# A change to a kernel

A Trainium2 kernel in raw Bass. Each change is traced through the code before it is run; then its result is given, and at the end why.

## The inputs

From the reference program:

~~~python
D_MODEL = 1024
BATCH = 1
SEQ = 128
DEPTH = 2
DEC_BATCH = 1
DEC_SEQ = 512
PAST_LEN = 128
GRID_W = 64
N_HEADS = 16
N_KV_HEADS = 4
HEAD_DIM = D_MODEL // N_HEADS
AXIS_DIM = HEAD_DIM // 2
ROPE_THETA = 10000.0
Q_BLOCK = 128
N_ATTN_LAYERS = (DEPTH + 1) // 2
N_CONV_LAYERS = DEPTH // 2
CONV_W = 3
PEER_HEADS = 8
N_KEYS = 128
N_EXPERTS = N_KEYS * N_KEYS
D_KEY = 256
D_KEY_HALF = D_KEY // 2
PEER_TOPK = 16
TOK_BLOCK = 128
N_MOD = 6
EPS = 1e-6
kernel_name = "hybrid_dit_gqa_shortconv_peer_step"
_drawn_inputs = setup_inputs
def setup_inputs(seed: int = 0) -> dict:
    key = jax.random.key(seed)
    ks = jax.random.split(key, 24)
    f32 = jnp.float32
    D = D_MODEL
    nrm = lambda k, shape, s: jax.random.normal(k, shape, f32) * s
    qkv_cols = (N_HEADS + 2 * N_KV_HEADS) * HEAD_DIM
    return {
        "x_prompt": nrm(ks[0], (BATCH, SEQ, D), 1.0),
        "x_sample": nrm(ks[1], (DEC_BATCH, DEC_SEQ, D), 1.0),
        "cache_k": nrm(ks[2], (DEC_BATCH, N_ATTN_LAYERS, PAST_LEN, N_KV_HEADS, HEAD_DIM), 1.0),
        "cache_v": nrm(ks[3], (DEC_BATCH, N_ATTN_LAYERS, PAST_LEN, N_KV_HEADS, HEAD_DIM), 1.0),
        "c": nrm(ks[4], (DEC_BATCH, D), 1.0),
        "c_ctx": nrm(ks[5], (D,), 1.0),
        "w_ada": nrm(ks[6], (DEPTH, D, N_MOD * D), 0.5 * D ** -0.5),
        "b_ada": nrm(ks[7], (DEPTH, N_MOD * D), 0.02),
        "norm_mix": 1.0 + nrm(ks[8], (DEPTH, D), 0.02),
        "norm_ffn": 1.0 + nrm(ks[9], (DEPTH, D), 0.02),
        "norm_final": 1.0 + nrm(ks[10], (D,), 0.02),
        "w_qkv": nrm(ks[11], (N_ATTN_LAYERS, D, qkv_cols), D ** -0.5),
        "q_gain": 1.0 + nrm(ks[12], (N_ATTN_LAYERS, HEAD_DIM), 0.02),
        "k_gain": 1.0 + nrm(ks[13], (N_ATTN_LAYERS, HEAD_DIM), 0.02),
        "w_o": nrm(ks[14], (N_ATTN_LAYERS, N_HEADS * HEAD_DIM, D), (N_HEADS * HEAD_DIM) ** -0.5),
        "w_bcx": nrm(ks[15], (N_CONV_LAYERS, D, 3 * D), D ** -0.5),
        "conv_w": nrm(ks[16], (N_CONV_LAYERS, CONV_W, D), CONV_W ** -0.5),
        "conv_b": nrm(ks[17], (N_CONV_LAYERS, D), 0.02),
        "w_conv_out": nrm(ks[18], (N_CONV_LAYERS, D, D), D ** -0.5),
        "w_pq": nrm(ks[19], (DEPTH, D, PEER_HEADS * D_KEY), D ** -0.5),
        "sub_keys": nrm(ks[20], (DEPTH, PEER_HEADS, 2, N_KEYS, D_KEY_HALF), D_KEY_HALF ** -0.5),
        "u_exp": nrm(ks[21], (DEPTH, N_EXPERTS, D), D ** -0.5),
        "v_exp": nrm(ks[22], (DEPTH, N_EXPERTS, D), PEER_HEADS ** -0.5),
    }
def setup_inputs(seed=0):
    import zlib
    import numpy as np
    out = dict(_drawn_inputs(seed))
    spreads = {}
    factors = {'cache_k': 5.233,
     'cache_v': 4.45,
     'norm_mix': 2.99,
     'norm_ffn': 4.348,
     'norm_final': 8.329,
     'q_gain': 8.0,
     'k_gain': 2.833,
     'conv_b': 27.588}
    for name, (base, spread) in spreads.items():
        noise = np.random.default_rng([zlib.crc32(name.encode()), seed]).standard_normal(out[name].shape)
        drawn = base * np.exp(spread * noise) if base else spread * noise
        out[name] = __import__('jax').numpy.asarray(drawn.astype(out[name].dtype))
    for name, factor in factors.items():
        out[name] = (out[name] * factor).astype(out[name].dtype)
    return out
~~~

## The kernel

This version passes the check below. Parts that the changes do not touch are left out, as marked.

~~~python
import math
import numpy as np
import concourse.bass as bass
from concourse import mybir
P = 128
ALU = mybir.AluOpType
ACT = mybir.ActivationFunctionType
F32 = mybir.dt.float32
F32R = mybir.dt.float32r
U32 = mybir.dt.uint32
AX_X = mybir.AxisListType.X
D = 1024
DJ = D // P
NS = 512
NP = 128
NT = NS + NP
# ... lines 17 to 20 left out
PH, NKEY, TOPK = 8, 128, 16
# ... lines 22 to 41 left out
_raw = _split = _proj = 0
for _name, _n in STREAM:
    RAW_AT[_name], SPLIT_AT[_name], PROJ_AT[_name] = _raw, _split, _proj
    _raw += _n
    _split += 0 if _name.startswith("ada") else _n
    _proj += 0 if _name.startswith(("ada", "dense")) else _n
RING = 6
PAIRS = DEPTH * N_ADA // 2
PAIR_0 = N_FIRST // 2
QKV_PAIR = {k: (PAIR_0 + k - 2,) for k in range(2, N_QKV)}
WO_PAIR = {k: (PAIR_0 + 10 + 2 * k, PAIR_0 + 11 + 2 * k) for k in range(7)}
BCX_PAIR = {k: (PAIR_0 + 24 + k - 2,) for k in range(2, 18)}
PAIR_BANK = (7, 6)
SLOT_TILE = (0, TT - 1, 1, 2, 3)
ROUTE_STEPS = 26
ROUTE_SPAN = ((0, 1), (11, 28), (28, 45), (45, 68), (68, 91))
EXP_AT = {9: 0, 25: 1, 42: 2, 65: 3, 88: 4}
PICKS_AT = {12: 0, 46: 1, 69: 2, 92: 3}
def _spread(a, b, k):
    return [a + (b - a) * i // k for i in range(k)]
def tile_of(g):
    return (NG + 4 * g) // P
def token_of(g):
    return (NG + 4 * g) % P
QUAD_BLOCK = _spread(13, 45, (P - NG) // 4) + _spread(47, 70, 32) + _spread(70, 93, 32) + _spread(93, 119, 32)
QUADS_AT = [[g for g in range(NQ) if QUAD_BLOCK[g] == n] for n in range(NB_E)]
# ... lines 68 to 73 stand in the diff
                u_exp, v_exp, u_blocks, v_blocks, g_dram, ge_dram, x_dram, yT, k_new, v_new):
    off = [16512]
    def sb(name, shape, dt, at=None):
        size = int(np.prod(shape[1:])) * 4
        if at is None:
            at = off[0]
            off[0] += size
        return nc.alloc_sbuf_tensor_at(name, shape, dt, offset=at), at
    X, at_X = sb("X", [P, DJ, NT], F32)
    H, at_H = sb("H", [P, DJ, NT], F32)
    HH, at_HH = sb("HH", [P, DJ, NT], F32R)
    HL, _ = sb("HL", [P, DJ, NT], F32R)
    BIG, at_BIG = sb("BIG", [P, HC, NT], F32)
    RW, _ = sb("RW", [P, RAW, DJ, P], F32)
    SH, _ = sb("SH", [P, 2, DJ, P], F32R)
    SL, _ = sb("SL", [P, 2, DJ, P], F32R)
    SK, at_SK = sb("SK", [P, HC, NKEY], F32)
    CO, _ = sb("CO", [P, C_ALL], F32)
    CAND, at_CAND = sb("CAND", [P, PH, TOPK, TOPK], F32)
    WK, at_WK = sb("WK", [P, HC, NKEY], F32)
    HTOK, at_HTOK = sb("HTOK", [P, D], F32)
    ACC, _ = sb("ACC", [P, D], F32)
    small, _ = sb("small", [P, 768], F32)
    at_small = [off[0] - 3072]
    def tiny(name, n, dt=F32, shape=None):
        t, _ = sb(name, shape or [P, n], dt, at=at_small[0])
        at_small[0] += 32 * -(-n // 8)
        return t
    CS = tiny("CS", 16, shape=[P, DJ, 2])
    M = tiny("M", 192, shape=[P, DEPTH, N_ADA, 2])
    GS = tiny("GS", 64, shape=[P, DEPTH, 2, DJ, 2])
    BA = tiny("BA", 96, shape=[P, DEPTH, N_ADA])
    GN = tiny("GN", 40, shape=[P, 5, DJ])
    HG = tiny("HG", 10)
    CV = tiny("CV", 32, shape=[P, DJ, 4])
    EP = tiny("EP", 1)
    MX = tiny("MX", 2)
    NB = tiny("NB", 2)
    RS = tiny("RS", 2)
# ... lines 113 to 116 left out
    V16, _ = sb("V16", [P, HC, TOPK], F32)
    I16, _ = sb("I16", [P, HC, TOPK], U32)
    TS, _ = sb("TS", [P, PH, TOPK], F32)
    PO, _ = sb("PO", [P, PH, TOPK], U32)
    AB, _ = sb("AB", [P, 2, PICKS], U32)
    ABF, _ = sb("ABF", [P, 2, PICKS], F32)
    I12, _ = sb("I12", [P, 2, PICKS], F32)
    EI, _ = sb("EI", [P, NPICK], U32)
    G, _ = sb("G", [P, PH, TOPK], F32)
    AA, _ = sb("AA", [P, NPICK], F32)
    WW, _ = sb("WW", [P, NPICK], F32)
    MR, _ = sb("MR", [P, 2, 2 * P], F32)
    CS4, _ = sb("CS4", [P, DJ, 32], F32)
    AW = [sb(f"AW{k}", [P, 2, DJ, P], F32, at=at)[0] for k, at in enumerate((at_HTOK, at_SK))]
    QB, _ = sb("QB", [P, 2, NT], F32, at=at_CAND)
    SC, _ = sb("SC", [P, TT, HC, NKEY], F32, at=at_BIG)
    ROWS = [sb(f"ROWS{k}", [P, D], F32, at=at_BIG + k * D * 4 if k < 4 else at_SK + (k - 4) * D * 4)[0]
            for k in range(RING)]
    GT, _ = sb("GT", [P, 2, NKEY, TG], F32, at=at_X)
    OH, _ = sb("OH", [P, 2, 2, 4, P], F32, at=at_H)
    PK, _ = sb("PK", [P, 2, 3, P], F32, at=at_H + 8192)
    GE, _ = sb("GE", [P, 4, NS], F32, at=at_H + 8192 + 3072)
    EQ, _ = sb("EQ", [P, PICKS, TOPK], F32, at=at_WK)
    GB = [sb(f"GB{k}", [P, NTG, GROUP, TG], F32, at=at)[0] for k, at in enumerate((at_BIG + 16384, at_HH))]
    GL, _ = sb("GL", [P, 4, NS], F32, at=at_BIG + 32768)
    WH, _ = sb("WH", [P, 4, NS], F32R, at=at_CAND)
    WL, _ = sb("WL", [P, 4, NS], F32R, at=at_WK)
    SQ, _ = sb("SQ", [P, 2, NT], F32, at=at_H)
    RN, _ = sb("RN", [P, 2, NT], F32, at=at_H + 2 * NT * 4)
    TR, _ = sb("TR", [P, 2, NS], F32, at=at_H + 4 * NT * 4)
    PR = [sb(f"PR{k}", [P, 2, NT], F32, at=at_H + at * NT * 4)[0] for k, at in enumerate((1, 5))]
    PT, _ = sb("PT", [P, 2, NT], F32, at=at_H + 3 * NT * 4)
    KC, _ = sb("KC", [P, 2, P], F32, at=at_CAND)
    VC, _ = sb("VC", [P, 2 * P], F32, at=at_CAND + 1024)
    SQR, _ = sb("SQR", [P, 3, NT], F32, at=at_WK)
    HH2, _ = sb("HH2", [P, DJ, NT], F32R, at=at_BIG + DJ * NT * 4)
    HL2, _ = sb("HL2", [P, DJ, NT], F32R, at=at_H)
# ... lines 154 to 160 stand in the diff
        return PSf[:, par * 1024:par * 1024 + NT]
    def at_var(n):
        return 2048 if n % 2 else 0
    def ps_halves(par):
        return PS[:, 2 * par:2 * par + 2, 0:NT // 2]
    def halves(ap):
        return ap.rearrange("p (b n) -> p b n", b=2)
    PIECES = ((NS, NT, 0), (0, NT // 2, 1), (NT // 2, NS, 1))
# ... lines 169 to 174 stand in the diff
    SEL = CO[:, C_SEL:C_SEL + 2]
    FOLD = CO[:, C_SEL:C_SEL + NG]
    COS, SIN = CO[:, C_COS:C_COS + NS], CO[:, C_SIN:C_SIN + NS]
    sem = nc.alloc_semaphore
    x_in, small_in, const_in, cache_in = sem("x_in"), sem("small_in"), sem("const_in"), sem("cache_in")
    sk_in = sem("sk_in")
    raw_in = [sem(f"raw_in{k}") for k in range(RAW)]
    raw_used = sem("raw_used")
    hi_done = sem("hi_done")
    proj_done = sem("proj_done")
    evac_done = sem("evac_done")
    eps_done, cs_done, mod_done = sem("eps_done"), sem("cs_done"), sem("mod_done")
# ... lines 187 to 192 stand in the diff
        sem(n) for n in ("hsq_done", "hvar_done", "hrt_done", "hq_done", "hrot_done", "hrope_done"))
    score_done, nb_done, exp_done, p_done, pt_done, ptc_done, pv_done, o_done = (
        sem(n) for n in ("score_done", "nb_done", "exp_done", "p_done", "pt_done",
                         "ptc_done", "pv_done", "o_done"))
    oh_done = sem("oh_done")
    act_lo, conv_hi, conv_lo = sem("act_lo"), sem("conv_hi"), sem("conv_lo")
    vt_ps, vt_done = sem("vt_ps"), sem("vt_done")
    sc_ps, sc_done = sem("sc_ps"), sem("sc_done")
    x_saved, x_back = sem("x_saved"), sem("x_back")
    ht_ps = sem("ht_ps")
    sm_in, sm_out = sem("sm_in"), sem("sm_out")
    ei_done = sem("ei_done")
    few_in, rows_free = sem("few_in"), sem("rows_free")
    few_copied, few_ps, few_done = sem("few_copied"), sem("few_ps"), sem("few_done")
    fold_ready, folded = sem("fold_ready"), sem("folded")
    row_in = [sem(f"row_in{k}") for k in range(RING)]
    rows_asked = sem("rows_asked")
    row_used = sem("row_used")
    a_done, g_done, acc_done, yt_done, peer_done = (
        sem(n) for n in ("a_done", "g_done", "acc_done", "yt_done", "peer_done"))
    y_done, out_done = sem("y_done"), sem("out_done")
    pick_ready, pick_ps, pick_done = sem("pick_ready"), sem("pick_ps"), sem("pick_done")
    oh_eq, oh_ready = sem("oh_eq"), sem("oh_ready")
    gq_done = sem("gq_done")
    gt_done = sem("gt_done")
    gw_done = [sem(f"gw_done{k}") for k in range(2)]
# ... lines 219 to 236 left out
    def squares_of(n, j):
        return SQR[:, j % 3] if n else H[:, j]
# ... lines 239 to 241 left out
    def _(sp):
        sp.dma_start(CS[:], cond).then_inc(small_in, 16)
        sp.dma_start(BA[:], bada).then_inc(small_in, 16)
        sp.dma_start(GN[:], gains).then_inc(small_in, 16)
# ... lines 246 to 262 left out
        sp.dma_start(CO[:, 0:C_COS], consts[:, 0:C_COS]).then_inc(const_in, 16)
        sp.dma_start(X[:], xT).then_inc(x_in, 16)
        for c in range(RAW, N_FIRST):
            chunk(c)
        def save_x(l):
            sp.wait_ge(xn_done, (2 * l + 2) * DJ)
            sp.dma_start(x_dram, X[:]).then_inc(x_saved, 16)
        def experts(l):
# ... lines 271 to 311 left out
            for n in range(NB_E):
# ... lines 313 to 320 left out
                if n == NB_E - 16:
                    sp.dma_start(X[:], x_dram).then_inc(x_back, 16)
        for k in range(N_QKV):
            chunk(RAW_AT["qkv"] + k)
            if k == 3:
                sp.dma_start(CO[:, C_COS:], consts[:, C_COS:]).then_inc(axes_in, 16)
# ... lines 327 to 401 left out
    def _(pe):
        mm = nc.tensor.matmul
        def modulation(name, first=0, end=N_ADA):
            g0, n0 = RAW_AT[name] // RAW, 0
            def rows(i, h):
# ... lines 407 to 409 left out
                for j in range(DJ):
                    g = j % 4
                    last = mm(PSf[32 * g:32 * g + 32, 2560 + h * 1024:2816 + h * 1024].rearrange(
                        "p (k n) -> p k n", k=2), CS4[:, j], RW[:, 2 * h:2 * h + 2, j], start=(j < 4), stop=(j >= 4))
                last.then_inc(raw_used, 2)
            def turn(i, h):
                pe.wait_ge(row_copied, i * 2 + (n0 + h + 3))
                for k in range(2):
                    last = mm(PSf[:, bass.ds(i * (2 * RAW) + (6 * 512 + 4 * h + 2 * k), 2)],
                              MR[:, h, k * P:(k + 1) * P], SEL, start=True, stop=True)
                last.then_inc(row_turned, 1)
            i0, i1 = first // RAW, end // RAW
# ... lines 422 to 424 left out
            with pe.Fori(i0 + 1, i1) as i:
                rows(i, 0)
                turn(i - 1, 1)
                rows(i, 1)
                turn(i, 0)
            turn(i1 - 1, 1)
        def pair_rows(i, place=0):
            n, at = i - PAIR_0, PAIR_BANK[place] * 512
            pe.wait_ge(aw_in[n % 2], 16 * (n // 2 + 1))
            pe.wait_ge(row_copied, 2 + i - 1)
            for j in range(DJ):
                g = j % 4
                last = mm(PSf[32 * g:32 * g + 32, at:at + 256].rearrange("p (k n) -> p k n", k=2),
                          CS4[:, j], AW[n % 2][:, :, j], start=(j < 4), stop=(j >= 4))
            last.then_inc(aw_used, 1)
        def pair_turn(i, first):
            pe.wait_ge(row_copied, 2 + i + 1)
            for k in range(2):
                at = 3840 + 4 * (i - first) + 2 * k
                last = mm(PSf[:, at:at + 2], MR[:, i % 2, k * P:(k + 1) * P], SEL, start=True, stop=True)
            last.then_inc(row_turned, 1)
        def pairs_at(table, k):
            first = min(p for t in table.values() for p in t)
            for i in table.get(k - 1, ()):
                pair_turn(i, first)
            for place, i in enumerate(table.get(k, ())):
# ... lines 451 to 466 stand in the diff
                    st, sp_ = (j == 0 and n == 0), (j == DJ - 1 and n == 2)
                    for b in range(2):
                        last = mm(PS[:, 2 * (k % 2) + b, 0:NT // 2], w[:, k % 2, j],
                                  a[:, j, b * (NT // 2):(b + 1) * (NT // 2)], start=st, stop=sp_)
            return last
        def first_products(name, ready, base, hi=HH, lo=HL):
            for k in range(2):
                wait_chunk(PROJ_AT[name], RAW_AT[name], k)
            for j in range(DJ):
                pe.wait_ge(ready, base + j + 1)
                for k in range(2):
                    for n, (w, a) in enumerate(((SH, hi), (SH, lo), (SL, hi))):
                        st, sp_ = (j == 0 and n == 0), (j == DJ - 1 and n == 2)
                        for b in range(2):
                            last = mm(PS[:, 2 * k + b, 0:NT // 2], w[:, k, j],
                                      a[:, j, b * (NT // 2):(b + 1) * (NT // 2)], start=st, stop=sp_)
                    if j == DJ - 1:
                        last.then_inc(proj_done, 1)
        def wait_chunk(s, raw, k):
            pe.wait_ge(raw_used, raw + k + 1)
            pe.wait_ge(evac_done, s + k + 1)
        def project(name, first, n, hi=HH, lo=HL, norm=None, pairs={}):
            for k in range(first, n):
                if pairs:
                    pairs_at(pairs, k)
                wait_chunk(PROJ_AT[name], RAW_AT[name], k)
                chunk_product(k, hi, lo).then_inc(proj_done, 1)
                if norm is not None and k >= 2:
                    variance(norm, k - 2)
# ... lines 496 to 501 stand in the diff
        pe.wait_ge(const_in, 16)
        pe.wait_ge(cs_done, 1)
# ... lines 504 to 509 stand in the diff
            pe.wait_ge(hsq_done, c + 1)
            if c > 0:
                pe.wait_ge(hrt_done, c)
            for b in range(2):
                last = mm(PS[:, 4 + b, 0:NT // 2], HEADM, SQ[:, c % 2, b * (NT // 2):(b + 1) * (NT // 2)],
                          start=True, stop=True)
            last.then_inc(hvar_done, 1)
        def swap_axes(c):
            pe.wait_ge(hq_done, c + 1)
            if c > 0:
                pe.wait_ge(hrope_done, c)
            mm(PS[:, 6], SWAP, BIG[:, c, 0:NS], start=True, stop=True).then_inc(hrot_done, 1)
        def turn_values(m):
            pe.wait_ge(evac_done, 2 + 10 + m + 1)
            for t in range(TT):
                last = nc.tensor.transpose(PSf[:, m * 1024 + t * P:m * 1024 + (t + 1) * P],
                                           BIG[:, 12 + m, t * P:(t + 1) * P], ID)
            last.then_inc(vt_ps, 1)
        for k in range(1, N_QKV):
            if k > 1:
                pairs_at(QKV_PAIR, k)
                wait_chunk(PROJ_AT["qkv"], RAW_AT["qkv"], k)
                chunk_product(k).then_inc(proj_done, 1)
            if k < 11:
                head_mean(k - 1)
            if k >= 2:
# ... lines 536 to 541 left out
        def scores(n):
# ... lines 543 to 546 left out
            for at, key in keys:
                for half in range(2):
                    a, b = half * HD, (half + 1) * HD
                    o = half * 1024 + at
                    last = mm(PSf[:, o:o + key.shape[-1]], BIG[a:b, c, qt * P:(qt + 1) * P], key[a:b],
# ... lines 552 to 554 left out
        def turn(n, half):
# ... lines 556 to 558 left out
            for kt in range(key_tiles(n)):
                at = 2048 + half * 512 + kt * P if kt < 4 else 3072 + half * P
                last = nc.tensor.transpose(PSf[:, at:at + P], PR[n % 2][:, half, kt * P:(kt + 1) * P], ID)
            last.then_inc(pt_done, 1)
        def values(n):
# ... lines 564 to 568 left out
            for kt in range(k):
                for half in range(2):
# ... lines 571 to 577 left out
                    last = mm(PSf[a:b, 3584:3584 + P], val, PT[:, half, kt * P:(kt + 1) * P],
# ... lines 579 to 592 left out
        project("wo", 0, N_WO, norm=1, pairs=WO_PAIR)
        def project_scores(l, name):
            pe.wait_ge(sk_in, 16 * (l + 1))
            pe.wait_ge(mod_done, 3 + l)
            def scores_of(k):
# ... lines 598 to 600 left out
                for slot, t in enumerate(SLOT_TILE):
                    at = 2048 + par * 1024 + slot * P
                    last = mm(PSf[:, at:at + P], QB[:, par, t * P:(t + 1) * P], SK[:, k], start=True, stop=True)
# ... lines 604 to 611 left out
        def experts(l, name):
            project_scores(l, name)
            for j in range(DJ):
                last = nc.tensor.transpose(PSf[:, 1024 + j * P:1024 + (j + 1) * P], H[:, j, NS:NT], ID)
            pe.wait_ge(sc_done, 2 + l * HC + N_PQ - 1)
            last = mm(IOTA_PS, ID, IOTA, start=True, stop=True)
# ... lines 618 to 620 left out
            for j in range(DJ):
                last = mm(PSf[:, 3072 + j * P:3072 + (j + 1) * P], ACC[:, j * P:(j + 1) * P], ID, start=True, stop=True)
            last.then_inc(few_ps, 1)
            r0 = RAW_AT[f"dense{l}"]
            def picks(t):
# ... lines 626 to 628 left out
                for q, src in enumerate((I12[:, 0], I12[:, 1], G[:].rearrange("p h k -> p (h k)"))):
                    last = nc.tensor.transpose(PSf[:, 2560 + q * P:2560 + (q + 1) * P], src, ID)
                last.then_inc(pick_ps, 1)
            def quad(g):
# ... lines 633 to 635 left out
                for q in range(4):
                    at = 3072 + par * 512 + q * P
                    last = mm(PSf[:, at:at + P], OH[:, par, 0, q], OH[:, par, 1, q], start=True, stop=True)
                last.then_inc(gq_done, 1)
            def u_product(n):
                pe.wait_ge(raw_used, r0 + n + 1)
                pe.wait_ge(gelu_done, l * NB_E + n + 1)
                for j in range(DJ):
                    for q, (w, a) in enumerate(((SH, HH), (SH, HL), (SL, HH))):
                        last = mm(PS[:, n % 2, NG:NS], w[:, n % 2, j], a[:, j, NG:NS],
                                  start=(j == 0 and q == 0), stop=(j == DJ - 1 and q == 2))
                last.then_inc(a_prod, 1)
            def v_products(i):
                for k in range(4):
                    pe.wait_ge(raw_used, i * 4 + (r0 + NB_E + k + 1))
                    pe.wait_ge(wl_done, i * 4 + (l * NB_E + k + 1))
                    for dj in range(DJ):
                        for m, (w, a) in enumerate(((SH, WH), (SH, WL), (SL, WH))):
                            start = isinstance(i, int) and i == 0 and k == 0 and m == 0
                            stop = isinstance(i, int) and i > 0 and k == 3 and m == 2
                            last = mm(PS[:, dj, NG:NS], w[:, k % 2, dj], a[:, k, NG:NS], start=start, stop=stop)
                    last.then_inc(v_prod, 1)
            for n in range(NB_E):
                if n in PICKS_AT:
                    picks(PICKS_AT[n])
                u_product(n)
                for g in QUADS_AT[n]:
                    if g == 0:
                        pe.wait_ge(few_done, l + 1)
                    quad(g)
            pe.wait_ge(gelu_done, 2 + (l + 1) * NB_E)
            pe.wait_ge(gt_done, 2 + (l + 1) * NQ)
            pe.wait_ge(pick_done, 4 * (l + 1))
            v_products(0)
            with pe.Fori(1, NB_E // 4 - 1) as i:
                v_products(i)
            v_products(NB_E // 4 - 1)
            pe.wait_ge(fold_ready, l + 1)
            for dj in range(DJ):
                last = mm(PS[:, dj, 0:NG], HTOK[:, dj * P:(dj + 1) * P], FOLD, start=True, stop=True)
            last.then_inc(folded, 1)
            pe.wait_ge(acc_done, l + 1)
            pe.wait_ge(v_acc, l * DJ + 4)
            for j in range(DJ):
                last = nc.tensor.transpose(PSf[:, 1024 + j * P:1024 + (j + 1) * P], ACC[:, j * P:(j + 1) * P], ID)
            last.then_inc(yt_done, 1)
# ... lines 682 to 687 stand in the diff
        first_products("co", conv_lo, 0, HH2, HL2)
        project("co", 2, N_CO, HH2, HL2, norm=3)
        experts(1, "pq1")
    @block.scalar
    def _(act):
        def split_high(name, g, k, s):
            act.wait_ge(raw_in[k], g * 16 + 16)
            act.wait_ge(proj_done, s + 1)
            nc.scalar.copy(SH[:, k % 2], RW[:, k]).then_inc(hi_done, 1)
        def split_chunk(name, k):
            split_high(name, RAW_AT[name] // RAW + k // RAW, k % RAW, PROJ_AT[name] + k)
        def pairs_out(table, k):
            for place, i in enumerate(table.get(k, ())):
                at = PAIR_BANK[place] * 512
                act.wait_ge(aw_used, i - PAIR_0 + 1)
                act.wait_ge(row_turned, 2 + i - 1)
                nc.scalar.copy(MR[:, i % 2], PSf[:, at:at + 256]).then_inc(row_copied, 1)
        def square(n, j):
            if n > 0 and j > 2:
                act.wait_ge(var_done, NORM_STEPS[n] + j - 2)
            if n == 0:
                act.wait_ge(x_in, 16)
            elif n in (1, 3):
                act.wait_ge(evac_done, 2 + PROJ_AT["wo" if n == 1 else "co"] + j + 1)
            else:
                act.wait_ge(v_acc, (n // 2 - 1) * DJ + j + 1)
            w = NS if n in (2, 4) else NT
            nc.scalar.square(squares_of(n, j)[:, 0:w], X[:, j, 0:w]).then_inc(sq_done, 1)
        def square_prompt(n):
            act.wait_ge(peer_done, n // 2)
            nc.scalar.square(H[:, :, NS:NT], X[:, :, NS:NT]).then_inc(sq_done, 1)
        def load_root():
# ... lines 720 to 726 stand in the diff
                if k >= 1 and name == "wo":
                    pairs_out(WO_PAIR, k - 1)
                if k >= 2:
                    square(norm, k - 2)
            load_root()
            split_chunk(following, 0)
            square(norm, DJ - 2)
            split_chunk(following, 1)
            square(norm, DJ - 1)
            root(norm)
        def norm(n):
            if n < 4:
                act.wait_ge(mod_done, n + 1)
            for j in range(DJ):
                act.wait_ge(xn_done, n * DJ + j + 1)
                f = n % 2
                for s, (a, b) in enumerate(((NS, NT), (0, NS))):
                    nc.scalar.activation(H[:, j, a:b], H[:, j, a:b], ACT.Identity,
                                         scale=GS[:, n // 2, f, j, s:s + 1],
                                         bias=M[:, n // 2, 3 * f * DJ + j, s:s + 1])
                act.drain()
                nc.scalar.copy(HH[:, j], H[:, j]).then_inc(h_done, 1)
        def copy_rows(name, first=0, end=N_ADA):
            n0 = 0
            with act.Fori(first // RAW, end // RAW) as i:
                for h in range(2):
                    act.wait_ge(raw_used, i * RAW + (RAW_AT[name] + 2 * h + 2))
                    act.wait_ge(row_turned, i * 2 + (n0 + h + 1))
                    nc.scalar.copy(MR[:, h], PSf[:, 2560 + h * 1024:2816 + h * 1024]).then_inc(row_copied, 1)
# ... lines 756 to 766 left out
        norm(0)
# ... lines 768 to 775 left out
        def head_roots(c):
# ... lines 777 to 779 left out
            nc.scalar.activation(halves(RN[:, c % 2]), ps_halves(2), ACT.Sqrt, bias=EP[:]).then_inc(hrt_done, 1)
# ... lines 781 to 793 left out
        def out_high(n):
            c, qt = UNITS[n]
            act.wait_ge(pv_done, n + 1)
            nc.scalar.copy(HH[:, c, qt * P:(qt + 1) * P], PSf[:, 3584:3584 + P]).then_inc(o_done, 1)
        def turned(n):
            w = key_tiles(n) * P
            for half in range(2):
                act.wait_ge(pt_done, 2 * n + half + 1)
                nc.scalar.copy(PT[:, half, 0:min(w, NS)],
                               PSf[:, 2048 + half * 512:2048 + half * 512 + min(w, NS)]).then_inc(ptc_done, 1)
            if w > NS:
                nc.scalar.copy(PT[:, :, NS:NT], PSf[:, 3072:3072 + 2 * P].rearrange("p (h k) -> p h k", h=2)
                               ).then_inc(ptc_done, 1)
        for n in range(len(UNITS)):
            w = key_tiles(n) * P
            for half in range(2):
# ... lines 810 to 812 left out
                nc.scalar.activation(PR[n % 2][:, half, 0:w], PSf[:, half * 1024:half * 1024 + w], ACT.Exp,
                                     bias=NB[:, half:half + 1], accum_out=RS[:, half:half + 1]).then_inc(exp_done, 1)
# ... lines 815 to 822 left out
        def experts(l, name):
            norm(2 * l + 1)
            act.drain()
            nc.scalar.copy(ACC[:].rearrange("p (j g t) -> p j g t", g=GQ, t=NG),
                           H[:, :, 0:NG].unsqueeze(2).to_broadcast([P, DJ, GQ, NG])).then_inc(few_copied, 1)
            def scores_out(k):
                act.wait_ge(sc_ps, l * HC + k + 1)
                at = 2048 + (k % 2) * 1024
                nc.scalar.copy(SC[:, :, k], PSf[:, at:at + NT].rearrange("p (s n) -> p s n", n=NKEY)).then_inc(sc_done, 1)
# ... lines 832 to 852 left out
            def layout(g):
# ... lines 854 to 861 left out
                nc.scalar.copy(out, PSf[:, at:at + 512].rearrange("p (t i) -> p t i", t=4)).then_inc(gt_done, 1)
# ... lines 863 to 871 left out
            def picks_out(t):
                act.wait_ge(pick_ps, l * 4 + t + 1)
                nc.scalar.copy(PK[:, t % 2].rearrange("p q t -> p (q t)"), PSf[:, 2560:2560 + 3 * P]).then_inc(pick_done, 1)
# ... lines 875 to 889 left out
            nc.scalar.copy(HTOK[:], PSf[:, 3072:4096]).then_inc(few_done, 1)
# ... lines 891 to 922 left out
        norm(2)
# ... lines 924 to 930 left out
                conv_high(q // 3 - 1)
        split_chunk("co", 0)
        split_chunk("co", 1)
        conv_high(DJ - 1)
        residual("co", 3, "pq1")
        experts(1, "pq1")
        load_root()
        for j in range(DJ):
            square(4, j)
        square_prompt(4)
        root(4)
        for j in range(DJ):
            act.wait_ge(y_done, j + 1)
            act.dma_start(yT[:, j], H[:, j]).then_inc(out_done, 16)
        act.wait_ge(out_done, 32 + 16 * DJ)
    @block.vector
    def _(dve):
        v = nc.vector
        def modulation(pair, *parts):
            dve.wait_ge(row_turned, 2 + pair + 1)
            for l, c0, c1, at in parts:
                v.tensor_tensor(M[:, l, c0:c1], PSf[:, at:at + 2 * (c1 - c0)].rearrange("p (c s) -> p c s", s=2),
                                BA[:, l, c0:c1].unsqueeze(2).to_broadcast([P, c1 - c0, 2]), ALU.add)
            dve.drain()
        def gains_of(l, f):
            return v.scalar_tensor_tensor(GS[:, l, f], M[:, l, (3 * f + 1) * DJ:(3 * f + 2) * DJ], 1.0,
# ... lines 957 to 972 stand in the diff
                scaled(j)
            if n == 0:
                modulation(PAIR_0 - 1, (0, 0, N_FIRST, 3072))
                gains_of(0, 0).then_inc(mod_done, 1)
            for j in range(DJ):
                if j + first < DJ:
                    scaled(j + first)
                low(j)
        def queries_out(l, name):
            for k in range(N_PQ):
                dve.wait_ge(proj_done, PROJ_AT[name] + k + 3)
                if k > 1:
                    dve.wait_ge(sc_ps, l * HC + k - 1)
                v.tensor_copy(halves(QB[:, k % 2]), ps_halves(k % 2)).then_inc(evac_done, 1)
        def gate_scalar(i, k, l, s):
            return M[:, l].rearrange("p c s -> p (c s)")[:, bass.ds(i * (2 * RAW) + (2 * 2 * DJ + 2 * k + s), 1)]
        def residual_out(name, n):
            with dve.Fori(0, n // RAW) as i:
                for k in range(RAW):
                    dve.wait_ge(proj_done, i * RAW + (PROJ_AT[name] + k + 3))
                    for a, b, s in PIECES:
                        x = X[:, bass.ds(i * RAW + k, 1), a:b].rearrange("p o n -> p (o n)")
                        h = a // (NT // 2)
                        last = v.scalar_tensor_tensor(x, PS[:, 2 * (k % 2) + h, a - h * (NT // 2):b - h * (NT // 2)],
                                                      gate_scalar(i, k, int(name == "co"), s), x, ALU.mult, ALU.add)
                    last.then_inc(evac_done, 1)
        def top16(vals, idx, src, wk, n, at_once):
# ... lines 1000 to 1003 left out
            dve.drain()
# ... lines 1005 to 1009 left out
            dve.drain()
# ... lines 1011 to 1014 left out
            dve.drain()
# ... lines 1016 to 1019 left out
            dve.drain()
        def route_halves(n):
# ... lines 1022 to 1026 left out
            v.tensor_tensor(CAND[:], vv[:, :, 0].unsqueeze(3).to_broadcast([P, PH, TOPK, TOPK]),
                            vv[:, :, 1].unsqueeze(2).to_broadcast([P, PH, TOPK, TOPK]), ALU.add)
            dve.drain()
            yield
        def route(n, picks_before):
# ... lines 1032 to 1041 left out
            v.tensor_tensor(G[:], TS[:], TS[:, :, 0:1].to_broadcast([P, PH, TOPK]), ALU.subtract).then_inc(sm_in, 1)
            dve.drain()
            v.tensor_copy(ABF[:], AB[:])
            dve.drain()
            yield
            fi = IF.rearrange("p (h c) k -> p h c k", c=2)
            for c in range(2):
                v.tensor_tensor(EQ[:], ABF[:, c].unsqueeze(2).to_broadcast([P, PICKS, TOPK]),
                                J16.unsqueeze(1).to_broadcast([P, PICKS, TOPK]), ALU.is_equal)
                dve.drain()
                yield
                e4 = EQ[:].rearrange("p (h k) j -> p h k j", k=TOPK)
                v.tensor_tensor(e4, e4, fi[:, :, c].unsqueeze(2).to_broadcast([P, PH, TOPK, TOPK]), ALU.mult)
                dve.drain()
                yield
                v.tensor_reduce(I12[:, c], EQ[:], AX_X, ALU.add)
                dve.drain()
                yield
            if n % TT < 2:
                last = v.scalar_tensor_tensor(EI[:, 0:PICKS], I12[:, 0], float(NKEY), I12[:, 1], ALU.mult, ALU.add)
# ... lines 1062 to 1065 left out
            dve.drain()
            v.reciprocal(Z[:], Z[:])
            dve.drain()
            v.tensor_tensor(G[:], G[:], Z[:].unsqueeze(2).to_broadcast([P, PH, TOPK]), ALU.mult)
        def experts(l):
            def one_hots(g):
# ... lines 1072 to 1075 left out
                v.tensor_tensor(OH[:, par], IOTA_PS.unsqueeze(1).unsqueeze(1).to_broadcast(shape),
                                pk[:, 0:2, t:t + 4].unsqueeze(3).to_broadcast(shape), ALU.is_equal).then_inc(oh_eq, 1)
            def wait_row(n):
                dve.wait_ge(row_in[n % RING], 16 * (n // RING + 1))
            def u_pick(s):
# ... lines 1081 to 1084 left out
                v.tensor_tensor_reduce(ROWS[n % RING][:], ROWS[n % RING][:], HTOK[:] if s < PG else HTOK_PS,
                                       1.0, 0.0, ALU.mult, ALU.add, AA[:, c:c + 1]).then_inc(row_used, 1)
            def v_pick(s):
                n, c, acc = (l * 2 + 1) * NPICK + s, (s + PICKS) % NPICK, HTOK if s < PG else ACC
                wait_row(n)
                v.scalar_tensor_tensor(acc[:], ROWS[n % RING][:], AA[:, c:c + 1], acc[:],
                                       ALU.mult, ALU.add).then_inc(row_used, 1)
            def route_slot(slot):
# ... lines 1093 to 1096 left out
                dve.drain()
                if slot == 1:
                    v.tensor_copy(WW[:, 0:PICKS], G[:].rearrange("p h k -> p (h k)"))
                    dve.drain()
                else:
                    dve.drain().then_inc(pick_ready, 1)
# ... lines 1103 to 1117 left out
            dve.drain().then_inc(a_done, 1)
            def weight(n):
# ... lines 1120 to 1123 left out
                v.tensor_tensor(w, w, GB[gb % 2][:, :, n % GROUP], ALU.mult).then_inc(w_done, 1)
# ... lines 1125 to 1134 left out
            for n in range(NB_E):
                if n + 2 < NB_E:
                    weight(n + 2)
                if n == 1:
# ... lines 1139 to 1141 left out
                    v.tensor_tensor(AA[:], AA[:], WW[:], ALU.mult)
                for s in range(NPICK):
                    if VPICK_AT[s] == n:
                        dve.drain()
                        v_pick(s)
                        if s == PG - 1:
                            dve.drain().then_inc(fold_ready, 1)
                if n + 2 < NB_E:
                    weight_low(n + 2)
            dve.drain().then_inc(acc_done, 1)
            dve.wait_ge(folded, l + 1)
            dve.wait_ge(x_back, 16 * (l + 1))
            for dj in range(DJ):
                x = X[:, dj, 0:NS]
                v.scalar_tensor_tensor(x, PS[:, dj], M[:, l, 5 * DJ + dj, 1:2], x, ALU.mult, ALU.add).then_inc(v_acc, 1)
            dve.wait_ge(yt_done, l + 1)
            for j in range(DJ):
                x = X[:, j, NS:NT]
                last = v.scalar_tensor_tensor(x, PSf[:, 1024 + j * P:1024 + (j + 1) * P],
                                              M[:, l, 5 * DJ + j, 0:1], x, ALU.mult, ALU.add)
# ... lines 1162 to 1168 left out
        dve.drain()
        v.memset(EP[:], EPS).then_inc(eps_done, 1)
        dve.wait_ge(small_in, 16 * 5)
        v.tensor_scalar(HG[:, 0:8], HG[:, 0:8], HD ** -0.5, None, ALU.mult)
        norm(0)
        def head_rope(c):
            dve.wait_ge(hrot_done, c + 1)
            v.tensor_tensor(TR[:, c % 2], PS[:, 6], SIN, ALU.mult)
            v.tensor_tensor(BIG[:, c, 0:NS], BIG[:, c, 0:NS], COS, ALU.mult)
            dve.drain()
            v.tensor_tensor(BIG[:, c, 0:NS], BIG[:, c, 0:NS], TR[:, c % 2], ALU.add).then_inc(hrope_done, 1)
        def head_scale(c):
            dve.wait_ge(hrt_done, c + 1)
            v.reciprocal(RN[:, c % 2], RN[:, c % 2])
            dve.drain()
            v.scalar_tensor_tensor(BIG[:, c], BIG[:, c], HG[:, c:c + 1], RN[:, c % 2],
                                   ALU.mult, ALU.mult).then_inc(hq_done, 1)
        for k in range(N_QKV):
            dve.wait_ge(proj_done, PROJ_AT["qkv"] + k + 3)
            to = k if k < 10 else k + 2
            v.tensor_copy(halves(BIG[:, to]), ps_halves(k % 2)).then_inc(evac_done, 1)
# ... lines 1190 to 1196 left out
        dve.drain().then_inc(mod_done, 1)
# ... lines 1198 to 1200 left out
        def out_low(n):
# ... lines 1202 to 1204 left out
            v.tensor_tensor(HL[:, c, at], PSf[:, 3584:3584 + P], HH[:, c, at].bitcast(F32),
                            ALU.subtract).then_inc(oh_done, 1)
        for n in range(len(UNITS)):
            w = key_tiles(n) * P
            for half in range(2):
                dve.wait_ge(score_done, 2 * n + half + 1)
                v.reduce_max(MX[:, half:half + 1], PSf[:, half * 1024:half * 1024 + w], AX_X)
                dve.drain()
                v.tensor_scalar(NB[:, half:half + 1], MX[:, half:half + 1], -1.0, None, ALU.mult).then_inc(nb_done, 1)
            for half in range(2):
                dve.wait_ge(exp_done, 2 * n + half + 1)
                v.reciprocal(RI[:, half:half + 1], RS[:, half:half + 1])
                dve.drain()
                pr = PR[n % 2][:, half, 0:w]
                v.tensor_scalar(pr, pr, RI[:, half:half + 1], None,
                                ALU.mult).then_inc(p_done, 1)
# ... lines 1221 to 1224 left out
        dve.drain().then_inc(act_lo, 1)
# ... lines 1226 to 1229 left out
        norm(1)
# ... lines 1231 to 1233 left out
        norm(2)
# ... lines 1235 to 1237 left out
        for q in range(N_BCX):
            j, part = q // 3, q % 3
            dve.wait_ge(proj_done, PROJ_AT["bcx"] + q + 3)
            ps = ps_halves(q % 2)
            if part == 0:
                v.tensor_copy(halves(GC[:]), ps).then_inc(evac_done, 1)
                dve.drain()
            elif part == 1:
                v.tensor_tensor(halves(UU[:]), halves(GC[:]), ps, ALU.mult).then_inc(evac_done, 1)
                dve.drain()
                v.tensor_scalar(CC[:], UU[:], CV[:, j, 1:2], CV[:, j, 3:4], ALU.mult, ALU.add)
                dve.drain()
                for a, b in ((0, NS), (NS, NT)):
                    v.scalar_tensor_tensor(CC[:, a + 1:b], UU[:, a:b - 1], CV[:, j, 0:1], CC[:, a + 1:b], ALU.mult, ALU.add)
                dve.drain()
                for a, b in ((0, NS), (NS, NT)):
                    v.scalar_tensor_tensor(CC[:, a:b - 1], UU[:, a + 1:b], CV[:, j, 2:3], CC[:, a:b - 1], ALU.mult, ALU.add)
                dve.drain()
                if j > 0:
                    conv_low(j - 1)
            else:
                v.tensor_tensor(halves(BIG[:, j]), halves(CC[:]), ps, ALU.mult).then_inc(evac_done, 1)
                dve.drain()
        conv_low(DJ - 1)
        modulation(PAIRS - 1, (1, 16, 48, 3840))
        gains_of(1, 1).then_inc(mod_done, 1)
        residual_out("co", N_CO)
        norm(3)
        queries_out(1, "pq1")
        experts(1)
        norm(4)
    block_cm.__exit__(None, None, None)
def _constants():
    c = np.zeros((P, C_ALL), np.float32)
    p = np.arange(P)
    c[:, C_MEAN:C_MEAN + P] = 1.0 / D
    c[:, C_HEAD:C_HEAD + P] = (p[:, None] // HD == p[None, :] // HD) / np.float32(HD)
    c[:, C_SWAP:C_SWAP + P] = p[:, None] == (p[None, :] ^ 16)
    c[:, C_ID:C_ID + P] = np.eye(P)
    c[:, C_IOTA:C_IOTA + NKEY] = np.arange(NKEY)
    for s in range(32):
        c[:, C_SEL + s] = p % 32 == s
    axis = HD // 2
    inv = (np.float32(10000.0) ** (-np.arange(0, axis, 2, dtype=np.float32) / np.float32(axis))).astype(np.float32)
    t = np.arange(NS)
    place = np.where((p % HD < axis)[:, None], (t // GRID_W)[None, :], (t % GRID_W)[None, :]).astype(np.float32)
    ang = (place * inv[p % 16][:, None]).astype(np.float32)
    c[:, C_COS:C_COS + NS] = np.cos(ang)
    c[:, C_SIN:C_SIN + NS] = np.sin(ang) * np.where(p % 32 < 16, -1.0, 1.0)[:, None]
    return c
def kernel(x_prompt, x_sample, cache_k, cache_v, c, c_ctx, w_ada, b_ada, norm_mix, norm_ffn, norm_final,
           w_qkv, q_gain, k_gain, w_o, w_bcx, conv_w, conv_b, w_conv_out, w_pq, sub_keys, u_exp, v_exp):
    import concourse.bacc as _bacc
    from concourse.bass_utils import run_bass_kernel_spmd as _run
    def cols(w):
        return np.ascontiguousarray(w.reshape(DJ, P, -1, P).transpose(2, 1, 0, 3))
    a = {k: np.asarray(v) for k, v in locals().items() if isinstance(v, (np.ndarray,)) or hasattr(v, "__array__")}
    heads = [(j // 4) * 8 + half * 4 + j % 4 for j in range(8) for half in range(2)]
    wqkv = a["w_qkv"][0]
    wq = wqkv[:, :HEADS * HD].reshape(D, HEADS, HD)[:, heads].reshape(D, D)
    wo = a["w_o"][0].reshape(HEADS, HD, D)[heads].reshape(D, D)
    bcx = cols(a["w_bcx"][0]).reshape(3, DJ, P, DJ, P)
    bcx = bcx[[1, 2, 0]].transpose(1, 0, 2, 3, 4).reshape(N_BCX, P, DJ, P)
    ada = np.concatenate([cols(a["w_ada"][0]), cols(a["w_ada"][1])])
    stream = np.concatenate([
        ada[:N_FIRST], cols(wq), cols(wqkv[:, HEADS * HD:]), cols(wo), cols(a["w_pq"][0]),
        bcx, cols(a["w_conv_out"][0]), cols(a["w_pq"][1])])
    x = np.concatenate([a["x_sample"][0], a["x_prompt"][0]])
    by_chunk = lambda m: np.ascontiguousarray(m.reshape(m.shape[:-1] + (DJ, P)))
    ins = {
        "xT": np.ascontiguousarray(x.reshape(NT, DJ, P).transpose(2, 1, 0)),
        "cond": np.ascontiguousarray(np.stack([a["c_ctx"], a["c"][0]]).reshape(2, DJ, P).transpose(2, 1, 0)),
# ... lines 1310 to 1325 left out
    outs = {"yT": (P, DJ, NT), "k_new": (P, 2, NP), "v_new": (P, 2, NP)}
# ... lines 1327 to 1336 left out
    y = r["yT"].transpose(2, 1, 0).reshape(NT, D)
    k = r["k_new"].transpose(2, 1, 0).reshape(1, 1, NP, KVH, HD)
    v = r["v_new"].reshape(1, 1, NP, KVH, HD)
    return (np.ascontiguousarray(y[NS:])[None], np.ascontiguousarray(y[:NS])[None],
            np.ascontiguousarray(k), np.ascontiguousarray(v))
~~~

## The check

Each version is built for the chip and then run in the instruction-level simulator with its race detector on. The run must end, and the outputs must be finite and agree with the reference within bounds. A version can fail by a data race, a semaphore race, a deadlock, NaN or inf, wrong values, a read of memory that it has not written, or a refusal by the build. The simulator fills memory that was never written with NaN and refuses most reads of bytes that still belong to an earlier tile. The race detector takes semaphore waits and drains, with what follows from them, as order. Queue order serves between TensorE's matmuls and transposes, except in the row-tile case below; on another engine it does not order a compute instruction's write after an earlier compute instruction's read, whatever the distance. It also counts as data races, when nothing orders them, two engines on one PSUM bank and 32-partition quadrant, reads included; two matmuls from different row tiles of one tiling mode into one bank and quadrant; and two Pool instructions in which different Q7 cores both read or both write the same 16 partitions, the cores being counted from each operand's start partition. A wait on an engine's compute instruction covers its earlier compute instructions. Most reads of SBUF or PSUM bytes last written under another tensor's name are refused, padding included.

## Change 1, to the kernel above

~~~diff
--- before.py
+++ after.py
@@ -68,6 +68,7 @@
 PICK_AT = (_spread(20, 28, 9) + _spread(28, 45, 21) + _spread(45, 68, 36) + _spread(68, 91, 36)
            + _spread(91, 127, NPICK - 102))
 VPICK_AT = _spread(2, NB_E, NPICK)
+SPREAD = D / 32.0
 C_MEAN, C_HEAD, C_SWAP, C_ID, C_IOTA, C_SEL, C_COS, C_SIN = 0, 128, 256, 384, 512, 640, 672, 1184
 C_ALL = 1696
 def hybrid_step(nc, xT, cond, consts, wstream, wpairs, bada, gains, hgain, convp, kcache, vcache, subk,
@@ -154,7 +155,7 @@
     GC, _ = sb("GC", [P, NT], F32, at=at_WK)
     UU, _ = sb("UU", [P, NT], F32, at=at_WK + 2560)
     CC, _ = sb("CC", [P, NT], F32, at=at_CAND)
-    RR, _ = sb("RR", [P, NT], F32, at=at_CAND + 2560)
+    SV, _ = sb("SV", [P, NT // 4], F32, at=at_CAND + 2560)
     PS = nc.alloc_psum_tensor("PS", [P, 8, 512], F32)
     PSf = PS[:].rearrange("p b n -> p (b n)")
     def ps_pair(par):
@@ -169,6 +170,8 @@
     MEAN, HEADM, SWAP, ID = (CO[:, c:c + P] for c in (C_MEAN, C_HEAD, C_SWAP, C_ID))
     IOTA = CO[:, C_IOTA:C_IOTA + NKEY]
     HTOK_PS = PSf[:, 1024:2048]
+    def rr_ps(n):
+        return ps_halves(2 if n else 1)
     IOTA_PS = PSf[:, 2048:2048 + NKEY]
     J16 = IOTA_PS[:, 0:TOPK]
     IF = PSf[:, 2176:2176 + HC * TOPK].rearrange("p (i k) -> p i k", k=TOPK)
@@ -187,6 +190,7 @@
     row_copied, row_turned = sem("row_copied"), sem("row_turned")
     axes_in = sem("axes_in")
     aw_in, aw_used = [sem(f"aw_in{k}") for k in range(2)], sem("aw_used")
+    ri_done, rr_done = sem("ri_done"), sem("rr_done")
     sq_done, var_done, rt_done, xn_done = sem("sq_done"), sem("var_done"), sem("rt_done"), sem("xn_done")
     h_done, hl_done = sem("h_done"), sem("hl_done")
     hsq_done, hvar_done, hrt_done, hq_done, hrot_done, hrope_done = (
@@ -451,16 +455,25 @@
                 pair_rows(i, place)
         def variance(n, j):
             pe.wait_ge(sq_done, NORM_STEPS[n] + j + 1)
-            at, sq = at_var(n), squares_of(n, j)
-            last = mm(PSf[:, at:at + NS], MEAN, sq[:, 0:NS], start=(j == 0), stop=(j == DJ - 1))
-            if n not in (2, 4):
-                last = mm(PSf[:, at + NS:at + NT], MEAN, sq[:, NS:NT], start=(j == 0), stop=(j == DJ - 1))
+            at, sq, w = at_var(n), squares_of(n, j), NT // 4
+            for g in range(4):
+                end = min((g + 1) * w, NS if n in (2, 4) else NT)
+                last = mm(PSf[32 * g:32 * g + 32, at:at + end - g * w], MEAN[:, 0:32], sq[:, g * w:end],
+                          start=(j == 0), stop=(j == DJ - 1))
             last.then_inc(var_done, 1)
         def variance_prompt(n):
             pe.wait_ge(sq_done, NORM_STEPS[n + 1])
+            w = NT // 4
             for j in range(DJ):
-                last = mm(PSf[:, NS:NT], MEAN, H[:, j, NS:NT], start=(j == 0), stop=(j == DJ - 1))
+                last = mm(PSf[96:128, w - NP:w], MEAN[:, 0:32], H[:, j, NS:NT], start=(j == 0), stop=(j == DJ - 1))
             last.then_inc(var_done, 1)
+        def spread_roots(n):
+            pe.wait_ge(ri_done, n + 1)
+            w, out = NT // 4, rr_ps(n)
+            for g in range(4):
+                last = mm(out[:, g // 2, (g % 2) * w:(g % 2 + 1) * w], MEAN[32 * g:32 * g + 32], SV[32 * g:32 * g + 32],
+                          start=True, stop=True)
+            last.then_inc(rr_done, 1)
         def chunk_product(k, hi=HH, lo=HL):
             for j in range(DJ):
                 for n, (w, a) in enumerate(((SH, hi), (SH, lo), (SL, hi))):
@@ -496,6 +509,7 @@
             if norm is not None:
                 variance(norm, DJ - 2)
                 variance(norm, DJ - 1)
+                spread_roots(norm)
         pe.sem_inc(proj_done, 2)
         pe.sem_inc(gq_done, 2)
         pe.sem_inc(row_turned, 2)
@@ -504,6 +518,7 @@
         modulation("ada", 0, 8)
         for j in range(DJ):
             variance(0, j)
+        spread_roots(0)
         modulation("ada", 8, N_FIRST)
         first_products("qkv", hl_done, 0)
         def head_mean(c):
@@ -682,6 +697,7 @@
             for j in range(DJ):
                 variance(2 * l + 2, j)
             variance_prompt(2 * l + 2)
+            spread_roots(2 * l + 2)
         experts(0, "pq")
         first_products("bcx", hl_done, 2 * DJ)
         project("bcx", 2, N_BCX, pairs=BCX_PAIR)
@@ -720,7 +736,7 @@
             nc.scalar.activation(TW[:], EP[:], ACT.Sqrt)
         def root(n):
             act.wait_ge(var_done, NORM_STEPS[n + 1])
-            nc.scalar.activation(RR[:], PSf[:, at_var(n):at_var(n) + NT], ACT.Sqrt, bias=EP[:]).then_inc(rt_done, 1)
+            nc.scalar.activation(SV[:], PSf[:, at_var(n):at_var(n) + NT // 4], ACT.Sqrt, bias=EP[:]).then_inc(rt_done, 1)
         def residual(name, norm, following):
             for k in range(2 if name == "co" else 0, DJ):
                 split_chunk(name, k)
@@ -957,16 +973,19 @@
                                           GN[:, 2 * l + f].unsqueeze(2).to_broadcast([P, DJ, 2]), ALU.add, ALU.mult)
         def norm(n):
             dve.wait_ge(rt_done, n + 1)
-            v.reciprocal(RR[:], RR[:])
-            dve.drain()
+            v.reciprocal(SV[:], SV[:]).then_inc(ri_done, 1)
+            dve.wait_ge(rr_done, n + 1)
             def scaled(j):
-                v.tensor_tensor(H[:, j], X[:, j], RR[:], ALU.mult).then_inc(xn_done, 1)
+                v.scalar_tensor_tensor(halves(H[:, j]), rr_ps(n), SPREAD, halves(X[:, j]), ALU.mult, ALU.mult).then_inc(xn_done, 1)
             def low(j):
                 dve.wait_ge(h_done, n * DJ + j + 1)
                 v.tensor_tensor(HL[:, j], H[:, j], HH[:, j].bitcast(F32), ALU.subtract).then_inc(hl_done, 1)
             if n == 4:
+                v.tensor_scalar(GN[:, 4], GN[:, 4], SPREAD, None, ALU.mult)
+                dve.drain()
                 for j in range(DJ):
-                    v.scalar_tensor_tensor(H[:, j], X[:, j], GN[:, 4, j:j + 1], RR[:], ALU.mult, ALU.mult).then_inc(y_done, 1)
+                    v.scalar_tensor_tensor(halves(H[:, j]), rr_ps(4), GN[:, 4, j:j + 1], halves(X[:, j]),
+                                           ALU.mult, ALU.mult).then_inc(y_done, 1)
                 return
             first = DJ if n == 0 else 2
             for j in range(first):
~~~

### Trace

1. The diff, hunk by hunk.
- `SPREAD = D / 32.0`, which is 32.
- `RR` [P, 640] becomes `SV` [P, 160] at `at_CAND + 2560`.
- `rr_ps(n)`: `ps_halves(1)` for n = 0 (banks 2, 3), else `ps_halves(2)` (banks 4, 5), columns 0:320 of each.
- New semaphores `ri_done`, `rr_done`.
- `variance`: four matmuls per j, each into PSUM quadrant g, with `MEAN[:, 0:32]`. `variance_prompt`: quadrant 3, columns 32:160. New `spread_roots`.
- `spread_roots` is called after the variances in `project`, after `variance(0, j)`, and after `variance_prompt`.
- `root` reads 160 PSUM columns and writes `SV`.
- DVE `norm`: reciprocal of `SV`, wait on `rr_done`, `scaled` reads PSUM; for n = 4 `GN[:, 4]` is scaled by `SPREAD`.

2. Shapes in `variance`, w = 160. `at_var(n)` is 2048 (bank 4) for odd n and 0 (bank 0) for even n. For n = 0, 1, 3: g = 0 takes tokens 0:160, g = 1 160:320, g = 2 320:480, g = 3 480:640, each written to partitions 32g:32g+32, columns at:at+160. For n = 2, 4: g = 3 has end = min(640, 512) = 512, so tokens 480:512 go to columns 0:32. The stationary operand is K = 128, M = 32, starting at SBUF partition 0, so all four are column tiles of one row position. Do the four open groups in one bank disturb each other? The Trainium skill, page "PSUM — Partial Sum Buffer", states that `first_mm` clears bits per bank and written quadrants, and that groups in different quadrants of one bank are independent. Each g owns one quadrant, so the sums stand.

3. `variance_prompt` writes `PSf[96:128, 32:160]` with `start=(j == 0)`. Its first matmul clears the bits of bank 0, quadrant 3, after the last `variance(n, 7)` in PE program order. The data in columns 0:32 stays and no later matmul adds to it. Tokens 512:640 land in columns 32:160, which matches 480 + 32 = 512. `root` waits `var_done >= NORM_STEPS[n + 1]`, and the count of increments per call is unchanged (one per `variance`, one per `variance_prompt`). All 128 × 160 values that `root` reads are written.

4. Arithmetic of `spread_roots`. `MEAN[32g:32g+32]` is [32, 128] of 1/1024; `SV[32g:32g+32]` is [32, 160] with identical rows r. The product is 32 · r / 1024 = r / 32 on all 128 partitions, and `SPREAD` = 32 restores r. Token placement: g = 0 to half 0 columns 0:160, g = 1 to half 0 columns 160:320, g = 2 to half 1 columns 0:160, g = 3 to half 1 columns 160:320, which is tokens 0..640 in the order of `halves(X[:, j])`. For n = 4 `GN[:, 4]` is scaled once, with `dve.drain()` before its use as pointer scalar. Values are right if the instructions are ordered.

5. Row tiles in `spread_roots`. Both operands of matmul g start at SBUF partition 32g with K = 32, so the four matmuls are row tiles 0, 32, 64, 96 of one tiling mode (32 rows, 128 columns). The output is `out[:, g // 2, (g % 2) * w:(g % 2 + 1) * w]`, all 128 partitions. For n = 0:
- g = 0: row tile 0, bank 2, columns 0:160, quadrants 0 to 3.
- g = 1: row tile 32, bank 2, columns 160:320, quadrants 0 to 3.
- g = 2: row tile 64, bank 3, columns 0:160.
- g = 3: row tile 96, bank 3, columns 160:320.

Is anything between g = 0 and g = 1? The loop holds only `mm(...)`; the single wait `pe.wait_ge(ri_done, n + 1)` stands before the loop and the single increment `last.then_inc(rr_done, 1)` after it. No drain, no semaphore. The same PSUM page of the Trainium skill states that different row tiles may not access one bank at once, that software must synchronise them, and that disjoint columns of one bank and quadrant still collide. The check counts exactly this case as a data race and withdraws queue order across row tiles. The pairs (g = 0, g = 1) and (g = 2, g = 3) are such cases. For comparison, `scores` sends its two row tiles to `half * 1024`, that is to different banks. The fault is present in every call, first in `spread_roots(0)`.

6. Is `spread_roots(0)` reached? PE runs `modulation("ada", 0, 8)`, eight `variance(0, j)`, then waits `ri_done >= 1`. DVE `norm(0)` waits `rt_done >= 1`, then increments `ri_done`. ACT's order of `root(0)` against `copy_rows` lies in lines 756 to 766, left out. If `root(0)` came after copies of the rows that PE makes in `modulation("ada", 8, N_FIRST)`, a cycle would form; the printed lines do not show one. The split of the PE modulation at 8 around the variances fits a root placed between the two parts.

7. Banks before that point. `variance(0, j)` writes bank 0; `rows` writes banks 5 and 7 (2560, 3584), `turn` bank 6 (3072). `root(0)` reads bank 0 after `var_done`, with no PE write to bank 0 until `first_products`, which waits on `hl_done`. No conflict arises ahead of step 5.

8. `SV` hazards. ACT writes it, DVE rewrites it after `rt_done`, PE reads it after `ri_done`. The next `root` follows `var_done` of later PE matmuls. `SV` is written under its own name by `root` before any read. These close on waits.

9. Later PSUM use of `rr_ps`. For n = 0, `first_products("qkv", hl_done, 0)` writes banks 0 to 3 after `hl_done >= 1`; `first = DJ`, so all eight `scaled` precede `low(0)` on DVE and the wait covers them. For n ≥ 1 the spread goes to banks 4, 5; for odd n bank 4 held the variance, read by `root` before `ri_done`. `first_products` then uses banks 0 to 3 only. For n = 2, 4, banks 4, 5 were read by the `v_acc` instructions and, through `PSf[:, 1024:2048]`, banks 2, 3; the DVE reciprocal that raises `ri_done` comes later on DVE and covers them. The later `scores_of` writes at 2048 wait in lines left out.

10. Legality. `scaled` has one PSUM tensor input, one SBUF tensor input and an immediate; the n = 4 form has an SBUF pointer scalar at partition 0. Whether the builder takes a row tile at partition 96 the printed lines do not show; the Trainium skill, page "TensorE: Matmul & The Clock Gate", lists 0/32/64/96 as tile positions. `SV` takes fewer bytes than `RR` did, at the same place inside `CAND`.

11. Weighing. Shapes, sums and semaphore counts hold. The one certain fault is in step 5: two matmuls from row tiles 0 and 32 write bank 2, same quadrants, back to back with no wait, on every schedule, in the first norm. A deadlock from step 6 or a refusal from step 10 rests on unseen lines. The forecast is a data race reported in `spread_roots(0)`.

Verdict before the run: it fails with a data race (chance of passing: 5 in 100).

### Result

The version failed with a data race.

~~~text
PsumBankConflict: PSUM bank conflict (core 0): PE WRITE(PS) and the earlier PE WRITE(PS) both use PSUM bank 2, partitions 0-31, and nothing orders them: the earlier instruction is PE instruction #73 and engine PE is only synchronized with PE instructions through #72. PSUM collision: two Tensor Engine matmuls from different row tiles (stationary operands at SBUF partitions 0 and 32, tiling mode 32x128) write the same PSUM bank quadrant (partitions 0-127 and 0-127) without ordering. The PE array runs different row tiles of one tiling mode concurrently; on trn2 this is NRT error 1004 (PSUM_COLLISION) at 4 or more fp32 columns per matmul and silently wrong sums at 1-2 columns.
Prior Instruction I-7397 :  PE Matmult wait:S[ri_done]>=1 out=[dt.float32@PS_set+1024:[[4096, 128], [1, 160]]] in=[dt.float32@SV_125_set:[[160, 32], [1, 160]], dt.float32@CO_58_set:[[1696, 32], [1, 128]]] start_tensor_calc=True stop_tensor_calc=True tile_size=(32, 128) tile_position=(0, 0) 
Current Instruction I-7398 :  PE Matmult out=[dt.float32@PS_set+1184:[[4096, 128], [1, 160]]] in=[dt.float32@SV_125_set+5120:[[160, 32], [1, 160]], dt.float32@CO_58_set+54272:[[1696, 32], [1, 128]]] start_tensor_calc=True stop_tensor_calc=True tile_size=(32, 128) tile_position=(32, 0) 
~~~

## Trying a fix

Step 5 found this fault: I-7397 and I-7398 are g = 0 and g = 1 of `spread_roots(0)`, row tiles 0 and 32 into bank 2. Banks 2 and 3 each hold two tiles, so completion waits between the matmuls are needed; they keep the layout `scaled` reads.

~~~diff
--- before.py
+++ after.py
@@ -472,7 +472,8 @@
             w, out = NT // 4, rr_ps(n)
             for g in range(4):
-                last = mm(out[:, g // 2, (g % 2) * w:(g % 2 + 1) * w], MEAN[32 * g:32 * g + 32], SV[32 * g:32 * g + 32],
-                          start=True, stop=True)
-            last.then_inc(rr_done, 1)
+                if g > 0:
+                    pe.wait_ge(rr_done, 4 * n + g)
+                mm(out[:, g // 2, (g % 2) * w:(g % 2 + 1) * w], MEAN[32 * g:32 * g + 32], SV[32 * g:32 * g + 32],
+                   start=True, stop=True).then_inc(rr_done, 1)
         def chunk_product(k, hi=HH, lo=HL):
             for j in range(DJ):
@@ -975,5 +976,5 @@
             dve.wait_ge(rt_done, n + 1)
             v.reciprocal(SV[:], SV[:]).then_inc(ri_done, 1)
-            dve.wait_ge(rr_done, n + 1)
+            dve.wait_ge(rr_done, 4 * n + 4)
             def scaled(j):
                 v.scalar_tensor_tensor(halves(H[:, j]), rr_ps(n), SPREAD, halves(X[:, j]), ALU.mult, ALU.mult).then_inc(xn_done, 1)
~~~

Each row tile now starts only after the previous one has completed, in all five calls. The new risk is the count: four increments per call, so DVE must wait for 4n + 4, and the next call's increments come only after the next `ri_done`, which DVE raises after that wait. The norms run in order 0 to 4, so the counts fit. Left-out waits around banks 4 and 5, which the race hid, remain the main doubt. Chance of passing: 86 in 100.

The patched version passed the check.

The pass confirms the cure, with the values and the counts of four per call; it was not run on a chip. The order is more than needed: the wait before g = 2 separates two banks, so the overlap of the row tiles across banks is given up. "completion waits between the matmuls are needed" is too strong for g = 1 and g = 2, which share no bank. The forecast's doubt about left-out waits around banks 4 and 5 did not come true.

## Why change 1 failed

The rule that decides the case is the one that step 5 took from the PSUM page, and the message repeats it: different row tiles of one tiling mode must not write one bank and quadrant unsynchronised. Disjoint columns do not help: the message's two outputs, 160 columns from 1024 and 160 from 1184, share none.

Before the change the norm had no row tiles: `variance` used the whole `MEAN` (K = 128), which left the sum on all 128 partitions.

The fault is one on a chip too (not run): page and message both give error 1004 from 4 fp32 columns per matmul, and these have 160.

The trace in hindsight. Step 5 decided the case and holds. Its claims for bank 3 and for the later calls were not shown by a message of their own, since the failing run reported only the first pair.

The runs settle two doubts. Step 6 rested on left-out ScalarE lines and a guess about where `root(0)` stands; the failing run reached `spread_roots(0)`, so no cycle blocks it. Step 10's doubt about a row tile at partition 96 is settled for the build, which accepted the kernel.

Step 5's remark on `scores` and step 9's on `scores_of` also rested on left-out lines. The patched version passed with both unchanged, and its outputs bear out the arithmetic of steps 2 to 4. No second fault showed.

To carry over. When a change slices both matmul operands at partitions 32g, list the PSUM bank and quadrants that each slice's matmul writes. Two row tiles of one tiling mode in one bank and quadrant need an order between them (a wait on the completion of the earlier one, or a drain) or separate banks, even at disjoint columns.
